# A change to a kernel

A Trainium2 kernel in raw Bass. Each change is traced through the code before it is run; then its result is given, and at the end why.

## The inputs

From the reference program:

~~~python
D_MODEL = 1024
BATCH = 1
SEQ = 512
DEPTH = 2
CHUNK = 64
QBLK = 128
POOL_WIDTH = D_MODEL
POOL_GROUPS = 4
POOL_GROUP = POOL_WIDTH // POOL_GROUPS
POOL_WINDOWS = (2, 4, 8, 16)
DIFF_QK_DIM = 128
DIFF_V_DIM = 2 * DIFF_QK_DIM
DIFF_HEADS = D_MODEL // DIFF_V_DIM
DIFF_QK_WIDTH = DIFF_HEADS * 2 * DIFF_QK_DIM
DIFF_V_WIDTH = DIFF_HEADS * DIFF_V_DIM
ROT_DIM = DIFF_QK_DIM // 4
ROPE_THETA = 500000.0
N_BRANCHES = 2
IN_WIDTH = POOL_WIDTH + 2 * DIFF_QK_WIDTH + DIFF_V_WIDTH + N_BRANCHES * D_MODEL
FFN_HIDDEN = -(-8 * D_MODEL // (3 * 256)) * 256
NORM_EPS = 1e-6
HEAD_DIM = 64
BRANCH_WIDTH = D_MODEL
N_BRANCH = 3
SSM_INNER = BRANCH_WIDTH
SSM_HEAD_DIM = 64
SSM_HEADS = SSM_INNER // SSM_HEAD_DIM
SSM_GROUPS = 4
SSM_HEADS_PER_GROUP = SSM_HEADS // SSM_GROUPS
SSM_STATE = 128
SSM_CONV_DIM = SSM_INNER + 2 * SSM_GROUPS * SSM_STATE
CONV_WIDTH = 4
SSD_CHUNK = 128
SWA_HEADS = BRANCH_WIDTH // HEAD_DIM
SWA_KV_HEADS = 4
SWA_GROUP = SWA_HEADS // SWA_KV_HEADS
def setup_inputs(seed=0):
    out = dict(first_inputs(seed))
    for name, value in second_inputs(seed + 1).items():
        if name != "x":
            out[name + "_2"] = value
    return out
def setup_inputs(seed=0):
    import zlib
    import numpy as np
    out = dict(_drawn_inputs(seed))
    spreads = {}
    factors = {'q_norm_g': 5.807,
     'k_norm_g': 5.933,
     'lam_k2': 4.165,
     'subln_g': 4.354,
     'pool_scale': 4.314,
     'norm2_g': 2.721,
     'conv_b_2': 41.787,
     'sinks_2': 64.0,
     'gate_bias_2': 15.19,
     'norm_w_2': 3.75,
     'd_skip_2': 64.0,
     'ssm_norm_w_2': 5.798,
     'f_bias_2': 64.0}
    for name, (base, spread) in spreads.items():
        noise = np.random.default_rng([zlib.crc32(name.encode()), seed]).standard_normal(out[name].shape)
        drawn = base * np.exp(spread * noise) if base else spread * noise
        out[name] = __import__('jax').numpy.asarray(drawn.astype(out[name].dtype))
    for name, factor in factors.items():
        out[name] = (out[name] * factor).astype(out[name].dtype)
    return out
~~~

## The kernel

This version passes the check below. Parts that the changes do not touch are left out, as marked.

~~~python
import math
from contextlib import ExitStack
import numpy as np
import concourse.bass as bass
from concourse import mybir
F32 = mybir.dt.float32
F32R = mybir.dt.float32r
I32 = mybir.dt.int32
ALU = mybir.AluOpType
ACT = mybir.ActivationFunctionType
AX = mybir.AxisListType
P = 128
D = 1024
S = 512
DEPTH = 2
KT = D // P
QB = S // P
FFN = 2816
FT = FFN // P
EPS = 1e-6
HEADS1 = 4
GROUPS = 4
UNITS = 16
WAVE = UNITS * P
W_POOL, W_POOLW, W_HEAD, W_OUT1, W_FFN, W_DOWN = 0, 8, 9, 25, 29, 51
# ... lines 26 to 28 left out
NWAVES = DEPTH * (N1 + N2)
P_N1, P_N2, P_PS, P_QG, P_KG, P_SUB, P_LAM, P_LINIT, P_LREST, NP1 = 0, 8, 16, 24, 25, 26, 28, 32, 33, 34
# ... lines 31 to 36 left out
FAR = 3.0e38
NEG = -1.0e30
# ... lines 39 to 44 stand in the diff
    c, k = divmod(u % UNITS, PAIRS)
    return 2 * c + k % 2, k // 2
# ... lines 47 to 68 left out
class Steps:
    def __init__(self, engine, sem, apart):
        self.engine, self.sem, self.apart, self.n, self.seen = engine, sem, apart, 0, 0
    def begin(self):
        assert self.seen == self.n
        self.apart(self.engine)
        self.engine.sem_clear(self.sem)
        self.n = self.seen = 0
    def __call__(self, instruction):
        instruction.then_inc(self.sem, 1)
        self.n += 1
    def done(self):
        self.engine.wait_ge(self.sem, self.n)
# ... lines 82 to 88 stand in the diff
            return stack.enter_context(nc.sbuf_tensor(name, shape, dt))
        def sem(name):
            return ctx.enter_context(nc.semaphore(name))
        psum = ctx.enter_context(nc.psum_tensor("banks", [P, 8, S], F32))
        def bank(n, m=1):
            return psum[:, n:n + m, :] if m > 1 else psum[:, n, :]
# ... lines 95 to 97 left out
        xhi = sb("xhi", [P, KT, S], F32R)
        xlo = sb("xlo", [P, KT, S], F32R)
        raw = [sb(f"raw{i}", [P, WAVE]) for i in range(2)]
# ... lines 101 to 107 left out
        wide_mask = sb("wide_mask", [P, C_C1 - C_WM2])
# ... lines 109 to 114 stand in the diff
            return wide_mask[:, S - w:S]
        big = ExitStack()
        yhi = sb("yhi", [P, KT, S], F32R, big)
        ylo = sb("ylo", [P, KT, S], F32R, big)
        merged = sb("merged", [P, KT, S], F32, big)
        sg = sb("sg", [P, KT, S], F32, big)
        mask_in = sg[:, 0, 0:P]
        t1 = ExitStack()
        pb = [sb(f"pb{i}", [P, 2, 16 + S], F32, t1) for i in range(3)]
# ... lines 124 to 138 left out
        second = ExitStack()
# ... lines 140 to 166 left out
        second.close()
        big.close()
        rot_k, swa_kv = q2[:, 3, :], v2[:, :, 128:256]
        swa_q, swa_v = (q2[:, 0:3, :], q3), (v2[:, :, 0:64], v2[:, :, 64:128])
# ... lines 171 to 176 stand in the diff
        ffn = ExitStack()
        hhi = sb("hhi", [P, FT, S], F32R, ffn)
        hlo = sb("hlo", [P, FT, S], F32R, ffn)
# ... lines 180 to 186 stand in the diff
        s_par_free = sem("s_par_free")
        raw_full = [sem(f"raw_full{i}") for i in range(2)]
        split = sem("split")
        wave_done = sem("wave_done")
        drained = [sem(f"drained{i}") for i in range(2)]
        act_own, dve_own = sem("act_own"), sem("dve_own")
        s_proj = [sem(f"projected_{b}") for b in "abc"]
        sems = {}
        def s(name):
            if name not in sems:
                sems[name] = sem(name)
            return sems[name]
        passed = {e.engine: sem("passed_" + n) for e, n in (
            (nc.tensor, "tensor"), (nc.scalar, "scalar"), (nc.vector, "vector"), (nc.gpsimd, "gpsimd"))}
        def apart(engine):
            engine.sem_inc(passed[engine.engine], 1)
# ... lines 203 to 213 stand in the diff
                for p in range(2):
                    sp.wait_ge(split, 2 * j + p - 1)
                    sp.dma_start(raw[p][:, :], weights[2 * j + p]).then_inc(raw_full[p], 16)
            sp.wait_ge(s("x_done"), 1)
            sp.dma_start(out, merged[:, :, :]).then_inc(s("stored"), 16)
            sp.wait_ge(s("stored"), 16)
        @block.gpsimd
        def _(pool):
            PART = WAVE // 4
            def split_wave(p, n):
                pool.wait_ge(raw_full[p], 8 * (n - p) + 16)
                apart(pool)
                def high(c):
                    w = slice(c * PART, (c + 1) * PART)
                    pool.tensor_scalar(whi[p][:, w], raw[p][:, w], 1.0, 1.0, ALU.mult, ALU.mult).then_inc(s("hi_written"), 1)
                def low(c):
                    w = slice(c * PART, (c + 1) * PART)
                    pool.wait_ge(s("hi_written"), 4 * n + c + 1)
                    return pool.tensor_tensor(wlo[p][:, w], raw[p][:, w], whi[p][:, w].bitcast(F32), ALU.subtract)
# ... lines 233 to 245 left out
        def _(pe):
            def start_wave(n, p, banks=True):
                pe.wait_ge(split, n + 1)
                if banks:
                    pe.wait_ge(drained[p], n - p + 2)
            def tile_product(dst, p, unit, hi, lo, ks, step=1, start=True, stop=True):
                for i, k in enumerate(ks):
                    w = slice((unit + i * step) * P, (unit + i * step + 1) * P)
                    last_k = i == len(ks) - 1
                    pe.matmul(dst, whi[p][:, w], hi[:, k, :], start=start and i == 0, stop=False)
                    pe.matmul(dst, whi[p][:, w], lo[:, k, :], start=False, stop=False)
                    mm = pe.matmul(dst, wlo[p][:, w], hi[:, k, :], start=False, stop=stop and last_k)
                return mm
            def wave_t(n, p, hi, lo, ready=None, first_bank=None, last_first=False):
                start_wave(n, p)
                first_bank = 2 * p if first_bank is None else first_bank
                if ready is None:
                    for f in range(2):
                        mm = tile_product(bank(first_bank + f), p, f * KT, hi, lo, range(KT))
                        if last_first and f == 0:
                            mm.then_inc(s("last_first"), 1)
                else:
                    for k in range(KT):
                        ready(k)
                        for f in range(2):
                            mm = tile_product(bank(first_bank + f), p, f * KT + k, hi, lo, [k],
                                              start=k == 0, stop=k == KT - 1)
                mm.then_inc(wave_done, 1)
# ... lines 274 to 299 left out
            def norm_sums(it, i, order):
                pe.wait_ge(s("norm_added"), 4 * it + i + 1)
                for b in range(QB):
                    mm = pe.matmul(psum[:, 4, b:b + 1], merged[:, order[i], b * P:(b + 1) * P], ones[:, 0:1],
                                   start=i == 0 and b == 0, stop=i == 3, skip_group_check=True)
                if i == 3:
                    mm.then_inc(s("norm_sums"), 1)
# ... lines 307 to 313 stand in the diff
                    if k % 2 == 0:
                        pe.wait_ge(s(name), 4 * L + k // 2 + 1)
                for i in range(4):
# ... lines 317 to 333 stand in the diff
                    pe.wait_ge(s("pooled"), 4 * L + g + 1)
                    if g >= 2:
                        pe.wait_ge(s("pool_read"), 4 * L + g - 1)
                    for f in range(2):
                        mm = tile_product(bank(4 + 2 * (g % 2) + f), 0, g * 4 + f * 2, yhi, ylo, (2 * g, 2 * g + 1))
# ... lines 339 to 341 left out
                mm.then_inc(wave_done, 1)
                pe.wait_ge(s_setup, 2)
                def tail(it, step):
                    if step == 0:
                        pe.wait_ge(s("o_added"), it + 1)
                        column_sums(psum[:, 4, 0:QB], sq4, [0]).then_inc(s("o_sums"), 1)
                    else:
                        pe.wait_ge(s("o_diag"), it + 1)
                        pe.matmul(bank(5), ones, sq4[:, 2, :], start=True, stop=True).then_inc(s("o_spread"), 1)
                def outputs_read(it):
                    pe.wait_ge(s("o_out"), it)
                def head(h, first):
# ... lines 354 to 432 left out
                    fill(1).then_inc(wave_done, 1)
                head(0, True)
# ... lines 435 to 445 stand in the diff
                    start_wave(base + W_DOWN + i, p, banks=False)
# ... lines 447 to 459 left out
                    mm.then_inc(wave_done, 1)
                down(0, 1, 2, start=True)
                pe.wait_ge(s("hidden"), FT * (L + 1))
                apart(pe)
                with pe.Fori(0, 4) as j:
                    down(2 * j + 1, 0, 4 * j + 4)
# ... lines 466 to 473 stand in the diff
                for p in range(2):
                    start_wave(base + p, p)
                    for k in range(KT):
                        if p == 0:
                            normed(L + 2 * DEPTH)(k)
                        mm = tile_product(bank(2 * p), p, k, xhi, xlo, [k], start=k == 0, stop=k == KT - 1)
                    mm.then_inc(wave_done, 1)
# ... lines 481 to 620 left out
                def swa_scores(k):
# ... lines 622 to 626 left out
                    r, hf = swa_unit(2 * k)
# ... lines 628 to 645 left out
                def swa_output(k):
                    g, m = divmod(k, SWA_PAIRS)
                    r, hf = swa_unit(2 * k)
# ... lines 649 to 795 left out
                output_waves(base + W_OUT2, 0, "merged2", L, L + 2 * DEPTH + 1, operand=(xhi, xlo))
            norm_spread(3 * DEPTH)
        @block.scalar
        def _(act):
# ... lines 800 to 805 stand in the diff
                        act.wait_ge(s("x_last"), output + 1)
                        act.activation(merged[:, t, :], x[:, t, :], ACT.Square).then_inc(s("last_squared"), 1)
                        act.wait_ge(s("x_pair"), 4 * it + i - 3)
                        act.activation(merged[:, t + 1, :], x[:, t + 1, :], ACT.Square).then_inc(s("norm_squared"), 1)
                        continue
# ... lines 811 to 834 stand in the diff
                act.activation(lamc[:, 2:4], psum[:, 4, 0:2], ACT.Exp).then_inc(s("lam_exp"), 1)
                act.wait_ge(s("phase1"), L + 1)
                apart(act)
                with act.Fori(0, HEADS1) as h:
                    it = L * HEADS1 + h
                    n = base + 4 * h + W_HEAD
                    for c, (b0, gain) in enumerate(((2, P_QG), (0, P_KG))):
                        act.wait_ge(wave_done, n + c + 1)
                        own.begin()
                        act.activation(sq4[:, 2 * c:2 * c + 2, :], bank(b0, 2), ACT.Square).then_inc(s("qk_squared"), 1)
# ... lines 845 to 860 left out
                    def turned_out(i):
                        act.wait_ge(s("turned1"), 4 * it + i + 1)
                        act.activation(at[:, 0:i + 1, i * P:(i + 1) * P],
                                       psum[:, 7, 0:(i + 1) * P].rearrange("p (j n) -> p j n", n=P),
                                       ACT.Copy).then_inc(s("turned_out1"), 1)
                    for i in range(QB):
# ... lines 867 to 869 left out
                        if i == 0:
                            act.wait_ge(wave_done, n + 3)
# ... lines 872 to 874 left out
                    act.activation(at[:, 0:2, :], bank(2, 2), ACT.Copy).then_inc(s("o_out"), 1)
                    act.wait_ge(s("o_out"), it + 1)
                    act.activation(sq4[:, 0:2, :], at[:, 0:2, :], ACT.Square).then_inc(s("o_squared"), 1)
                    act.wait_ge(wave_done, n + 4)
                    act.activation(qk[:, 0:2, :], bank(0, 2), ACT.Tanh, scale=0.5).then_inc(s("gate1"), 1)
# ... lines 880 to 888 stand in the diff
                        act.wait_ge(wave_done, n + 1)
# ... lines 890 to 896 stand in the diff
            act.dma_start(wide_mask[:, :], const[:, C_WM2:C_C1]).then_inc(s("rot2"), 16)
            with act.Fori(0, DEPTH) as L:
                base = L * N2 + DEPTH * N1
                act.wait_ge(s("x_out2"), L + 1)
                act.dma_start(par[:, 0:NP2], par2[L]).then_inc(s_par, 16)
                act.wait_ge(s_par, 16 * (L + DEPTH + 1))
# ... lines 903 to 1004 left out
                def swa_half_out(i):
# ... lines 1006 to 1009 left out
                    else:
                        act.wait_ge(wave_done, swa + w + 1)
# ... lines 1012 to 1015 left out
                    elif kind == "z":
                        act.activation(fox_y[g % 2][:, half, :], bank(b), ACT.Tanh, scale=0.5).then_inc(s("swa_z"), 1)
                    else:
                        f = 2 * g + half
# ... lines 1020 to 1026 stand in the diff
                act.wait_ge(wave_done, swa + 1)
                swa_kv_out(0, 2)
                swa_v_out(0)
                act.wait_ge(wave_done, swa + 2)
# ... lines 1031 to 1073 left out
                def half_out(w, half):
# ... lines 1075 to 1077 left out
                    else:
                        act.wait_ge(wave_done, n + 1)
# ... lines 1080 to 1082 left out
                    if kind == 0 and g < GROUPS:
                        act.activation(fox_y[g % 2][:, half, :], src, ACT.Tanh, scale=0.5).then_inc(s("fox_z"), 1)
# ... lines 1085 to 1088 left out
                    elif kind == 3:
                        act.activation(fox_v[to][:, 2 * half:2 * half + 2, :], src.rearrange("p (b n) -> p b n", b=2), ACT.Copy)\
                           .then_inc(drained[p], 1)
# ... lines 1092 to 1098 stand in the diff
                for k in range(STEPS):
# ... lines 1100 to 1115 left out
        def _(dve):
            own = Steps(dve, dve_own, apart)
            def rsqrt(b, n, scale):
                m, u, v, root = (psum[:, b, 64 + 16 * i:64 + 16 * i + n] for i in range(4))
                r = rstd[:, 0:n]
                own(dve.tensor_scalar(m, psum[:, b, 0:n], scale, EPS, ALU.mult, ALU.add))
                own.done()
                own(dve.tensor_scalar(r.bitcast(I32), m.bitcast(I32), -0.5, MAGIC, ALU.mult, ALU.add))
                for to in (r, r, root):
                    own.done()
                    own(dve.scalar_tensor_tensor(u, r, -0.5, m, ALU.mult, ALU.mult))
                    own.done()
                    own(dve.scalar_tensor_tensor(v, u, 1.0, r, ALU.mult, ALU.mult))
                    own.done()
                    own(dve.scalar_tensor_tensor(to, v, 1.5, r, ALU.add, ALU.mult))
                own.done()
                return root
            def diagonals(dst, root):
# ... lines 1134 to 1139 stand in the diff
                root = rsqrt(4, QB, 1.0 / D)
                diagonals(sg[:, 0, :], root).then_inc(s(name + "_diag"), 1)
                dve.wait_ge(s(name + "_spread"), it + 1)
                def low(t):
                    dve.wait_ge(s(name + "_hi"), KT * it + t + 1)
                    dve.tensor_tensor(xlo[:, t, :], merged[:, t, :], xhi[:, t, :].bitcast(F32), ALU.subtract)\
                       .then_inc(s(name + "_split"), 1)
                if last_norm(it):
                    for t in range(KT):
                        own(dve.scalar_tensor_tensor(merged[:, t, :], x[:, t, :], par[:, gain + t:gain + t + 1], bank(5),
                                                     ALU.mult, ALU.mult))
                    own.done()
                    return
                for t in range(KT):
                    dve.scalar_tensor_tensor(merged[:, t, :], x[:, t, :], par[:, gain + t:gain + t + 1], bank(5),
                                             ALU.mult, ALU.mult).then_inc(s(name + "_scaled"), 1)
                    if t >= 1:
                        dve.wait_ge(s(name + "_scaled"), KT * it + t)
                        low(t - 1)
                dve.wait_ge(s(name + "_scaled"), KT * it + KT)
                low(KT - 1)
            def add_squares(it, i, order):
                dve.wait_ge(s("norm_squared"), 4 * it + i + 1)
                dve.tensor_tensor(merged[:, order[i], :], merged[:, order[i], :], merged[:, order[i] + 1, :], ALU.add)\
                   .then_inc(s("norm_added"), 1)
            for first in drained:
# ... lines 1166 to 1184 stand in the diff
                                      ALU.mult, ALU.mult))
# ... lines 1186 to 1230 left out
                with dve.Fori(0, HEADS1) as h:
# ... lines 1232 to 1245 left out
                    root = rsqrt(6, 16, 1.0 / P)
# ... lines 1247 to 1255 left out
                    dve.nop().then_inc(s("k_ready"), 1)
# ... lines 1257 to 1263 stand in the diff
                    def combine(i):
# ... lines 1265 to 1272 left out
                        dve.scalar_tensor_tensor(pr[:, 0, w], pr[:, 0, w], rs[:, 2 * i:2 * i + 1], pr[:, 1, w],
                                                 ALU.mult, ALU.subtract).then_inc(s("weights1"), 1)
# ... lines 1275 to 1288 left out
                    root = rsqrt(4, QB, 1.0 / 256)
                    diagonals(sq4[:, 2, :], root).then_inc(s("o_diag"), 1)
# ... lines 1291 to 1295 left out
                    own(dve.tensor_tensor(merged[:, bass.ds(2 * h, 2), :], merged[:, bass.ds(2 * h, 2), :], at[:, 2:4, :], ALU.add))
                    own.done()
                    dve.nop().then_inc(s("head_done"), 1)
                    t = bass.ds(2 * h, 2)
# ... lines 1300 to 1311 stand in the diff
                            dve.wait_ge(s("last_squared"), output + 1)
                        else:
                            dve.tensor_tensor(x[:, t:t + 2, :], x[:, t:t + 2, :], bank(2 * p, 2), ALU.add)\
                               .then_inc(s("x_pair"), 1)
# ... lines 1316 to 1324 stand in the diff
                        dve.wait_ge(s("silu1"), m + 1)
                        own(dve.scalar_tensor_tensor(hg[:, p, :], hg[:, p, :], 1.0, bank(2 * p), ALU.add, ALU.mult))
                        own.done()
                        own(dve.scalar_tensor_tensor(hf[:, p, :], hg[:, p, :], 0.5, bank(2 * p + 1), ALU.mult, ALU.mult))
                        own.done()
                        dve.nop().then_inc(s("hid"), 1)
                        dve.nop().then_inc(drained[p], 2)
# ... lines 1332 to 1346 stand in the diff
            with dve.Fori(0, DEPTH) as L:
                base = L * N2 + DEPTH * N1
                dve.wait_ge(s_par, 16 * (L + DEPTH + 1))
                norm("norm", L + 2 * DEPTH, R_N)
# ... lines 1351 to 1356 left out
                for a, c in enumerate((R_DTB, R_FB)):
                    dve.wait_ge(wave_done, base + a + 1)
# ... lines 1359 to 1401 left out
                with dve.Fori(0, GROUPS) as g:
# ... lines 1403 to 1474 left out
                    def output(t):
# ... lines 1476 to 1503 left out
                    root = rsqrt(4, QB, 1.0 / 256)
# ... lines 1505 to 1531 left out
                def swa_rope(g, piece):
# ... lines 1533 to 1538 left out
                    dve.tensor_tensor(q, q, turned, ALU.add).then_inc(s("swa_roped"), 1)
                def swa_maxima(u):
# ... lines 1541 to 1547 stand in the diff
                                                     nsink[:, sink:sink + 1], ALU.add, ALU.min, st2[:, 1, c + b:c + b + 1]))
                    own.done()
# ... lines 1550 to 1562 left out
                def swa_use(i):
# ... lines 1564 to 1566 left out
                    elif kind == "z":
                        yg = fox_y[g % 2][:, half, :]
                        dve.wait_ge(s("swa_z"), 2 * (L * GROUPS + g) + half + 1)
                        dve.scalar_tensor_tensor(yg, yg, 1.0, bank(3 - i % 2), ALU.add, ALU.mult).then_inc(drained[w % 2], 1)
                def swa_gated(g):
                    yg = fox_y[g % 2]
                    p, count = swa_drained(SWA_HALVES.index((SWA_WAVES.index(("z", g)), "z", g, 1)))
                    dve.wait_ge(s("swa_outputs"), SWA_STEPS * L + SWA_PAIRS * (g + 1))
                    dve.wait_ge(drained[p], swa + count)
# ... lines 1576 to 1582 stand in the diff
                    swa_rope(0, piece)
# ... lines 1584 to 1615 left out
                def fox_maxima(u):
# ... lines 1617 to 1623 stand in the diff
                def fox_divide(u):
# ... lines 1625 to 1631 left out
                def fox_gate(g, half):
                    yg = fox_y[g % 2][:, half, :]
                    dve.wait_ge(s("fox_z"), 2 * (L * GROUPS + g) + half + 1)
                    dve.scalar_tensor_tensor(yg, yg, 1.0, bank(2 + half), ALU.add, ALU.mult).then_inc(drained[1], 1)
                def fox_gated(g):
                    yg = fox_y[g % 2]
                    dve.wait_ge(s("fox_outputs"), STEPS * L + PAIRS * (g + 1))
                    dve.wait_ge(drained[1], fox + 4 * g + 6)
# ... lines 1640 to 1646 stand in the diff
                for k in range(STEPS):
# ... lines 1648 to 1687 left out
def columns(v):
    return np.asarray(v).reshape(-1, P).T
# ... lines 1690 to 1697 left out
def halves(w):
    order = np.arange(w.shape[-1]).reshape(-1, 8, 16)[:, [0, 2, 1, 3, 4, 5, 6, 7]].reshape(-1)
# ... lines 1700 to 1754 left out
def params2(d):
# ... lines 1756 to 1760 left out
    for i in range(DEPTH):
        tables.append(np.concatenate([
# ... lines 1763 to 1769 left out
            columns(np.repeat(d["d_skip_2"][i], 64)),
            columns(d["ssm_norm_w_2"][i]),
# ... lines 1772 to 1777 stand in the diff
    c[:, C_ID:C_ID + P] = np.eye(P)
# ... lines 1779 to 1802 left out
def kernel(**inputs):
    import concourse.bacc as bacc
    from concourse.bass_utils import run_bass_kernel_spmd
    d = {name: np.asarray(value) for name, value in inputs.items()}
    waves = [w for i in range(DEPTH) for w in pack1(i, d)] + [w for i in range(DEPTH) for w in pack2(i, d)]
    arrays = {
        "weights": np.stack(waves),
# ... lines 1810 to 1815 stand in the diff
    args = [nc.dram_tensor(name, a.shape, F32, kind="ExternalInput").ap() for name, a in arrays.items()]
    out = nc.dram_tensor("out", (P, KT, S), F32, kind="ExternalOutput").ap()
    program(nc, *args, out)
    result = run_bass_kernel_spmd(nc, [arrays], core_ids=[0]).results[0]["out"]
    return np.asarray(result).transpose(1, 0, 2).reshape(D, S).T.reshape(1, S, D)
~~~

## The check

Each version is built for the chip and then run in the instruction-level simulator with its race detector on. The run must end, and the outputs must be finite and agree with the reference within bounds. A version can fail by a data race, a semaphore race, a deadlock, NaN or inf, wrong values, a read of memory that it has not written, or a refusal by the build. The simulator fills memory that was never written with NaN and refuses most reads of bytes that still belong to an earlier tile.

## Change 1, to the kernel above

~~~diff
--- before.py
+++ after.py
@@ -39,6 +39,8 @@
 MAGIC = 1597463007.0
 IN_ORDER = (0, 2, 4, 6)
 DOWN_ORDER = (4, 0, 2, 6)
+def tiles(order):
+    return [t + i for t in order for i in range(2)]
 PAIRS = 8
 STEPS = GROUPS * PAIRS
 def fox_unit(u):
@@ -82,7 +84,7 @@
         self.seen = self.n
     def done_before(self, last):
         self.engine.wait_ge(self.sem, self.n - last)
-def program(nc, weights, par1, par2, const, x_in, out, NWAVES=NWAVES):
+def program(nc, weights, par1, par2, const, norm_gains, x_in, out, NWAVES=NWAVES):
     ctx = ExitStack()
     with ctx:
         def sb(name, shape, dt=F32, stack=ctx):
@@ -109,6 +111,7 @@
         nsink = sb("nsink", [P, 64])
         rstd = sb("rstd", [P, 16])
         lamc = sb("lamc", [P, 64])
+        gains = sb("gains", [P, 64])
         ident = cst[:, C_ID:C_ID + P]
         ones = cst[:, C_ONE:C_ONE + P]
         def blocked(w):
@@ -171,6 +174,7 @@
         fox_q = (sg[:, 0:4, :], q2)
         fox_v = (sg[:, 4:6, :].rearrange("p a n -> p (a n)").rearrange("p (c n) -> p c n", c=QB), v2)
         fox_y = (yb2[:, 0:2, :], yb2[:, 2:4, :])
+        spread = sg[:, 7, :]
         cv = merged[:, 0:4, :]
         xdt = merged[:, 4:6, :].rearrange("p a n -> p (a n)").rearrange("p (c n) -> p c n", c=QB)
         dm = merged[:, 6:8, :]
@@ -180,7 +184,7 @@
         hg = sb("hg", [P, 2, S], F32, ffn)
         hf = sb("hf", [P, 2, S], F32, ffn)
         ffn.close()
-        s_x, s_const = sem("s_x"), sem("s_const")
+        s_x, s_const = [sem(f"s_x{i}") for i in range(2)], sem("s_const")
         s_masks, s_tables = sem("s_masks"), sem("s_tables")
         s_setup = sem("s_setup")
         s_par = sem("s_par")
@@ -203,11 +207,13 @@
         block = ctx.enter_context(nc.Block())
         @block.sync
         def _(sp):
-            sp.dma_start(x[:, :, :], x_in).then_inc(s_x, 16)
+            sp.dma_start(raw[0][:, :], weights[0]).then_inc(raw_full[0], 16)
+            sp.dma_start(gains[:, :], norm_gains).then_inc(s_x[0], 16)
+            for i, t in enumerate(DOWN_ORDER):
+                sp.dma_start(x[:, t:t + 2, :], x_in[:, t:t + 2, :]).then_inc(s_x[i // 2], 16)
             sp.dma_start(cst[:, :], const[:, 0:C_MT]).then_inc(s_const, 16)
+            sp.dma_start(raw[1][:, :], weights[1]).then_inc(raw_full[1], 16)
             sp.dma_start(mask_in, const[:, C_MT:C_WM1]).then_inc(s_masks, 16)
-            for p in range(2):
-                sp.dma_start(raw[p][:, :], weights[p]).then_inc(raw_full[p], 16)
             sp.dma_start(rot[:, :, :], const[:, C_C1:C_C2].rearrange("p (a n) -> p a n", a=2)).then_inc(s_tables, 16)
             sp.dma_start(wide_mask[:, 0:S], const[:, C_WM1:C_WM2]).then_inc(s_tables, 16)
             with sp.Fori(1, NWAVES // 2) as j:
@@ -307,7 +313,22 @@
             def norm_spread(it):
                 pe.wait_ge(s("norm_diag"), it + 1)
                 pe.matmul(bank(5), ones, sg[:, 0, :], start=True, stop=True).then_inc(s("norm_spread"), 1)
-            def output_waves(first, q, name, L, it, between=None, operand=(yhi, ylo)):
+            def raw_waves(it, n, p, order, between):
+                for w in range(2):
+                    start_wave(n + w, (p + w) % 2)
+                    for i, k in enumerate(range(KT) if w else order):
+                        if w == 0:
+                            pe.wait_ge(s("z_split"), KT * it + i + 1)
+                        for f in range(2):
+                            mm = tile_product(bank(2 * ((p + w) % 2) + f), (p + w) % 2, f * KT + k, xhi, xlo, [k],
+                                              start=i == 0, stop=i == KT - 1)
+                        if i == KT - 1:
+                            mm.then_inc(wave_done, 1)
+                        elif w == 1:
+                            mm.then_inc(s("z_read"), 1)
+                        if (w, i) in between:
+                            between[w, i]()
+            def output_waves(first, q, name, L, it, between=None, operand=(yhi, ylo), last=True):
                 def ready(k):
                     if between is not None and k in (1, 4):
                         between(k // 3)
@@ -317,17 +338,20 @@
                     wave_t(first + i, (q + i) % 2, *operand, ready if i == 0 else None, last_first=i == 3)
                     if i:
                         norm_sums(it, i - 1, IN_ORDER)
-                norm_sums(it, 3, IN_ORDER)
+                if last:
+                    norm_sums(it, 3, IN_ORDER)
             def normed(it):
                 return lambda k: pe.wait_ge(s("norm_split"), KT * it + k + 1)
             pe.wait_ge(s_const, 16)
-            for i in range(4):
-                norm_sums(0, i, IN_ORDER)
             with pe.Fori(0, DEPTH) as L:
                 base = L * N1
-                norm_spread(2 * L)
-                for g in range(4):
-                    wave_t(base + 2 * g, 0, xhi, xlo, normed(2 * L) if g == 0 else None)
+                def pool_sums(i):
+                    return lambda: norm_sums(2 * L, i, DOWN_ORDER)
+                raw_waves(2 * L, base, 0, tiles(DOWN_ORDER),
+                          {(0, 1): pool_sums(0), (0, 3): pool_sums(1), (0, 5): pool_sums(2), (0, 6): pool_sums(3),
+                           (1, 1): lambda: norm_spread(2 * L)})
+                for g in range(1, 4):
+                    wave_t(base + 2 * g, 0, xhi, xlo, normed(2 * L) if g == 1 else None)
                     wave_t(base + 2 * g + 1, 1, xhi, xlo)
                 start_wave(base + W_POOLW, 0, banks=False)
                 for g in range(4):
@@ -435,11 +459,13 @@
                 with pe.Fori(1, HEADS1) as h:
                     head(h, False)
                 outputs_read((L + 1) * HEADS1)
-                output_waves(base + W_OUT1, 1, "merged1", L, 2 * L + 1, lambda step: tail((L + 1) * HEADS1 - 1, step))
-                norm_spread(2 * L + 1)
-                wave_t(base + W_FFN, 1, xhi, xlo, normed(2 * L + 1))
-                wave_t(base + W_FFN + 1, 0, xhi, xlo)
-                with pe.Fori(1, FT // 2) as j:
+                output_waves(base + W_OUT1, 1, "merged1", L, 2 * L + 1, lambda step: tail((L + 1) * HEADS1 - 1, step),
+                             last=False)
+                raw_waves(2 * L + 1, base + W_FFN, 1, tiles(IN_ORDER),
+                          {(0, 3): lambda: norm_sums(2 * L + 1, 3, IN_ORDER), (0, 6): lambda: norm_spread(2 * L + 1)})
+                wave_t(base + W_FFN + 2, 1, xhi, xlo, normed(2 * L + 1))
+                wave_t(base + W_FFN + 3, 0, xhi, xlo)
+                with pe.Fori(2, FT // 2) as j:
                     wave_t(base + 2 * j + W_FFN, 1, xhi, xlo)
                     wave_t(base + 2 * j + W_FFN + 1, 0, xhi, xlo)
                 def down(i, p, k0, start=False, stop=False):
@@ -466,8 +492,8 @@
                     down(2 * j + 2, 1, 4 * j + 6)
                 down(9, 0, 20)
                 down(10, 1, 0, stop=True)
-                for i in range(4):
-                    norm_sums(2 * L + 2, i, DOWN_ORDER)
+            for i in range(4):
+                norm_sums(2 * DEPTH, i, DOWN_ORDER)
             with pe.Fori(0, DEPTH) as L:
                 base = L * N2 + DEPTH * N1
                 norm_spread(L + 2 * DEPTH)
@@ -800,6 +826,31 @@
             own = Steps(act, act_own, apart)
             def copy_hi(dst, src, name):
                 act.activation(dst, src, ACT.Copy).then_inc(s(name), 1)
+            def z_high(it, t):
+                act.activation(xhi[:, t, :], x[:, t, :], ACT.Copy, scale=gains[:, bass.ds(KT * it + t, 1)])\
+                   .then_inc(s("z_hi"), 1)
+            def raw_squares(it, order, output=None):
+                for i, t in enumerate(order):
+                    if output is not None and i == 3:
+                        act.wait_ge(s("x_last"), output + 1)
+                        act.activation(merged[:, t, :], x[:, t, :], ACT.Square).then_inc(s("last_squared"), 1)
+                        z_high(it, t)
+                        act.wait_ge(s("x_pair"), 4 * it + i - 3)
+                        act.activation(merged[:, t + 1, :], x[:, t + 1, :], ACT.Square).then_inc(s("norm_squared"), 1)
+                        z_high(it, t + 1)
+                        continue
+                    if isinstance(it, int):
+                        act.wait_ge(s_x[i // 2], 32 + 16 * (i < 2))
+                    else:
+                        act.wait_ge(s("x_pair"), 4 * it + i - 3)
+                    for f in range(2) if i < 3 else ():
+                        z_high(it, t + f)
+                    act.activation(merged[:, t:t + 2, :], x[:, t:t + 2, :], ACT.Square).then_inc(s("norm_squared"), 1)
+                    for f in range(2) if i == 3 else ():
+                        z_high(it, t + f)
+            def spread_out(it):
+                act.wait_ge(s("norm_spread"), it + 1)
+                act.activation(spread, bank(5), ACT.Copy).then_inc(s("spread_out"), 1)
             def squares(it, order, output=None):
                 for i, t in enumerate(order):
                     if output is not None and i == 3:
@@ -811,24 +862,32 @@
                     if not isinstance(it, int):
                         act.wait_ge(s("x_pair"), 4 * it + i - 3)
                     act.activation(merged[:, t:t + 2, :], x[:, t:t + 2, :], ACT.Square).then_inc(s("norm_squared"), 1)
-            def norm(name, it):
+            def norm(name, it, second=None):
                 for t in range(KT):
                     act.wait_ge(s(name + "_scaled"), KT * it + t + 1)
+                    if second is not None and t < KT - 1:
+                        act.wait_ge(s("z_read"), (KT - 1) * it + t + 1)
+                    elif second is not None:
+                        act.wait_ge(wave_done, second)
                     copy_hi(xhi[:, t, :], merged[:, t, :], name + "_hi")
-            act.wait_ge(s_x, 16)
-            squares(0, IN_ORDER)
+            raw_squares(0, DOWN_ORDER)
             with act.Fori(0, DEPTH) as L:
                 base = L * N1
                 act.wait_ge(s("x_out"), L + 1)
                 act.dma_start(par[:, 0:NP1], par1[L]).then_inc(s_par, 16)
                 act.wait_ge(s_par, 16 * (L + 1))
-                norm("norm", 2 * L)
+                spread_out(2 * L)
+                norm("norm", 2 * L, base + 2)
                 for g in range(4):
-                    act.wait_ge(wave_done, base + 2 * g + 1)
-                    act.wait_ge(s("pool_taken"), 4 * L + g + 1)
-                    act.activation(pb[0][:, :, 16:], bank(0, 2), ACT.Copy).then_inc(drained[0], 2)
-                    act.wait_ge(wave_done, base + 2 * g + 2)
-                    act.activation(sg[:, 2 * g:2 * g + 2, :], bank(2, 2), ACT.Tanh, scale=0.5).then_inc(drained[1], 2)
+                    if g:
+                        act.wait_ge(wave_done, base + 2 * g + 1)
+                        act.wait_ge(s("pool_taken"), 4 * L + g + 1)
+                        act.activation(pb[0][:, :, 16:], bank(0, 2), ACT.Copy).then_inc(drained[0], 2)
+                        act.wait_ge(wave_done, base + 2 * g + 2)
+                        act.activation(sg[:, 2 * g:2 * g + 2, :], bank(2, 2), ACT.Tanh, scale=0.5).then_inc(drained[1], 2)
+                    else:
+                        act.wait_ge(s("raw_scaled"), 3 * L + 1)
+                        act.activation(sg[:, 0:2, :], sg[:, 0:2, :], ACT.Tanh, scale=0.5)
                     act.wait_ge(s("pool_avg"), 4 * L + g + 1)
                     copy_hi(yhi[:, 2 * g:2 * g + 2, :], ppool[:, :, :], "pool_hi")
                 act.wait_ge(wave_done, base + W_HEAD)
@@ -880,9 +939,16 @@
                     act.wait_ge(s("head_done"), it + 1)
                     apart(act)
                     copy_hi(yhi[:, bass.ds(2 * h, 2), :], merged[:, bass.ds(2 * h, 2), :], "merged_hi")
-                squares(2 * L + 1, IN_ORDER, L)
-                norm("norm", 2 * L + 1)
-                with act.Fori(0, FT // 2) as j:
+                raw_squares(2 * L + 1, IN_ORDER, L)
+                spread_out(2 * L + 1)
+                norm("norm", 2 * L + 1, base + W_FFN + 2)
+                for q, p in enumerate((1, 0)):
+                    m = FT * L + q
+                    act.wait_ge(s("raw_scaled"), 3 * L + q + 2)
+                    act.activation(hg[:, p, :], hf[:, p, :], ACT.Tanh, scale=0.5).then_inc(s("silu1"), 1)
+                    act.wait_ge(s("hid"), m + 1)
+                    copy_hi(hhi[:, q, :], hf[:, p, :], "hid_hi")
+                with act.Fori(1, FT // 2) as j:
                     for q, p in enumerate((1, 0)):
                         n = base + 2 * j + W_FFN + q
                         m = FT * L + 2 * j + q
@@ -890,7 +956,7 @@
                         act.activation(hg[:, p, :], bank(2 * p), ACT.Tanh, scale=0.5).then_inc(s("silu1"), 1)
                         act.wait_ge(s("hid"), m + 1)
                         copy_hi(hhi[:, 2 * j + q, :], hf[:, p, :], "hid_hi")
-                squares(2 * L + 2, DOWN_ORDER)
+                raw_squares(2 * L + 2, DOWN_ORDER)
             act.wait_ge(s("x_out"), DEPTH + 1)
             act.dma_start(rot[:, :, :], const[:, C_C2:C_KEEP].rearrange("p (a n) -> p a n", a=2)).then_inc(s("rot2"), 16)
             act.dma_start(keep[:, :], const[0:16, C_KEEP:C_KEEP + S]).then_inc(s("rot2"), 16)
@@ -1020,7 +1086,7 @@
                         act.activation(sg[:, f, :], bank(b), ACT.Tanh, scale=0.5, bias=par[:, R_GB + 8 + f:R_GB + 9 + f])\
                            .then_inc(drained[w % 2], 1)
                 def swa_y_hi(g):
-                    act.wait_ge(s("swa_gated"), L * GROUPS + g + 1)
+                    act.wait_ge(s("y_gated"), 2 * L * GROUPS + g + 1)
                     copy_hi(yhi[:, 2 * g:2 * g + 2, :], fox_y[g % 2], "swa_hi")
                 act.wait_ge(s_proj[0], L + 1)
                 apart(act)
@@ -1092,7 +1158,7 @@
                     else:
                         act.activation(fox_q[to][:, 2 * kind - 2 + half, :], src, ACT.Copy).then_inc(drained[p], 1)
                 def fox_y_hi(g):
-                    act.wait_ge(s("fox_gated"), L * GROUPS + g + 1)
+                    act.wait_ge(s("y_gated"), (2 * L + 1) * GROUPS + g + 1)
                     copy_hi(yhi[:, 2 * g:2 * g + 2, :], fox_y[g % 2], "fox_hi")
                 fox_expo(0)
                 fox_expo(1)
@@ -1134,6 +1200,28 @@
                 return dve.tensor_tensor(dst.rearrange("p (b t) -> p b t", t=P),
                                          ident[:, None, :].to_broadcast([P, QB, P]),
                                          root[:, :, None].to_broadcast([P, QB, P]), ALU.mult)
+            def z_low(it, i, t):
+                dve.wait_ge(s("z_hi"), KT * it + i + 1)
+                dve.scalar_tensor_tensor(xlo[:, t, :], x[:, t, :], gains[:, bass.ds(KT * it + t, 1)],
+                                         xhi[:, t, :].bitcast(F32), ALU.mult, ALU.subtract).then_inc(s("z_split"), 1)
+            def raw_norm(it, between):
+                own.begin()
+                dve.wait_ge(s("norm_sums"), it + 1)
+                root = rsqrt(4, QB, 1.0 / D)
+                diagonals(sg[:, 0, :], root).then_inc(s("norm_diag"), 1)
+                dve.wait_ge(s("spread_out"), it + 1)
+                def low(t):
+                    dve.wait_ge(s("norm_hi"), KT * it + t + 1)
+                    dve.tensor_tensor(xlo[:, t, :], merged[:, t, :], xhi[:, t, :].bitcast(F32), ALU.subtract)\
+                       .then_inc(s("norm_split"), 1)
+                for t in range(KT):
+                    dve.scalar_tensor_tensor(merged[:, t, :], x[:, t, :], gains[:, bass.ds(KT * it + t, 1)], bank(5),
+                                             ALU.mult, ALU.mult).then_inc(s("norm_scaled"), 1)
+                    if t >= 1:
+                        low(t - 1)
+                    if t in between:
+                        between[t]()
+                low(KT - 1)
             def norm(name, it, gain):
                 own.begin()
                 dve.wait_ge(s(name + "_sums"), it + 1)
@@ -1166,19 +1254,36 @@
                 dve.sem_inc(first, 2)
             for first in (s("x_out"), s("x_out2"), s("pool_taken"), s("swa_read"), s("fox_read")):
                 dve.sem_inc(first, 1)
-            for i in range(4):
-                add_squares(0, i, IN_ORDER)
+            dve.wait_ge(s_x[0], 48)
+            for i, t in enumerate(DOWN_ORDER):
+                if i == 2:
+                    dve.wait_ge(s_x[1], 32)
+                for f in range(2):
+                    z_low(0, 2 * i + f, t + f)
+                add_squares(0, i, DOWN_ORDER)
             dve.wait_ge(s_const, 16)
             dve.tensor_copy(identr[:, :], ident).then_inc(s_setup, 1)
             dve.wait_ge(s_masks, 16)
             dve.tensor_copy(seg_mask[:, :], mask_in).then_inc(s_setup, 1)
             with dve.Fori(0, DEPTH) as L:
                 base = L * N1
-                dve.wait_ge(s_par, 16 * (L + 1))
-                norm("norm", 2 * L, P_N1)
+                def first_pool():
+                    dve.wait_ge(wave_done, base + 1)
+                    dve.wait_ge(s("pool_taken"), 4 * L + 1)
+                    dve.tensor_tensor(pb[0][:, :, 16:], bank(0, 2), spread[:, None, :].to_broadcast([P, 2, S]), ALU.mult)\
+                       .then_inc(drained[0], 2)
+                def first_gate():
+                    dve.wait_ge(wave_done, base + 2)
+                    own(dve.tensor_tensor(sg[:, 0:2, :], bank(2, 2), spread[:, None, :].to_broadcast([P, 2, S]), ALU.mult))
+                    own.done()
+                    dve.nop().then_inc(s("raw_scaled"), 1)
+                    dve.nop().then_inc(drained[1], 2)
+                raw_norm(2 * L, {3: first_pool})
                 own.begin()
+                first_gate()
                 for i in range(3):
                     own(dve.memset(pb[i][:, :, 0:16], 0.0))
+                dve.wait_ge(s_par, 16 * (L + 1))
                 own(dve.tensor_scalar(par[:, P_PS:P_PS + 8], par[:, P_PS:P_PS + 8], 0.5, None, ALU.mult))
                 own(dve.tensor_tensor(lamc[:, 0:2], par[:, P_LAM:P_LAM + 4:2], par[:, P_LAM + 1:P_LAM + 4:2], ALU.mult))
                 own(dve.tensor_scalar(par[:, P_SUB:P_SUB + 2], par[:, P_SUB:P_SUB + 2], par[:, P_LREST:P_LREST + 1], 0.5,
@@ -1257,7 +1362,7 @@
                     def maxi(u):
                         i, c = divmod(u, 2)
                         dve.wait_ge(s("scores1"), 8 * it + u + 1)
-                        dve.nop().then_inc(s("scores_seen"), 1)
+                        dve.nop().then_inc(passed[dve.engine], 1)
                         sc = psum[:, 4 + u % 3, 0:(i + 1) * P]
                         dve.tensor_tensor_reduce(sc, sc, blocked((i + 1) * P), rqs[:, 4 * c + i:4 * c + i + 1], FAR,
                                                  ALU.add, ALU.min, nm[:, u:u + 1]).then_inc(s("max1"), 1)
@@ -1300,12 +1405,14 @@
                     dve.wait_ge(s("merged_hi"), it + 1)
                     dve.tensor_tensor(ylo[:, t, :], merged[:, t, :], yhi[:, t, :].bitcast(F32), ALU.subtract)\
                        .then_inc(s("merged1"), 1)
-                def residual(first, q, it, output):
+                def residual(first, q, it, output, raw=False):
                     for i, t in enumerate(IN_ORDER):
                         p = (q + i) % 2
                         if i == 3:
                             dve.wait_ge(s("last_first"), output + 1)
                             dve.tensor_tensor(x[:, t, :], x[:, t, :], bank(2 * p), ALU.add).then_inc(s("x_last"), 1)
+                            if raw:
+                                z_low(it, 2 * i, t)
                         dve.wait_ge(wave_done, first + i + 1)
                         if i == 3:
                             dve.tensor_tensor(x[:, t + 1, :], x[:, t + 1, :], bank(2 * p + 1), ALU.add).then_inc(s("x_pair"), 1)
@@ -1316,9 +1423,32 @@
                         dve.wait_ge(s("x_pair"), 4 * it + i - 3)
                         dve.nop().then_inc(drained[p], 2)
                         add_squares(it, i, IN_ORDER)
-                residual(base + W_OUT1, 1, 2 * L + 1, L)
-                norm("norm", 2 * L + 1, P_N2)
-                with dve.Fori(0, FT // 2) as j:
+                        if raw:
+                            for f in range(2) if i < 3 else (1,):
+                                z_low(it, 2 * i + f, t + f)
+                residual(base + W_OUT1, 1, 2 * L + 1, L, raw=True)
+                up = sg[:, 5:7, :]
+                def first_hidden(q, p):
+                    dve.wait_ge(wave_done, base + W_FFN + q + 1)
+                    dve.tensor_tensor(hf[:, p, :], bank(2 * p), spread, ALU.mult).then_inc(s("raw_scaled"), 1)
+                    own(dve.tensor_tensor(up[:, p, :], bank(2 * p + 1), spread, ALU.mult))
+                    dve.wait_ge(s("raw_scaled"), 3 * L + q + 2)
+                    own.done()
+                    dve.nop().then_inc(drained[p], 2)
+                raw_norm(2 * L + 1, {3: lambda: first_hidden(0, 1)})
+                first_hidden(1, 0)
+                for q, p in enumerate((1, 0)):
+                    m = FT * L + q
+                    dve.wait_ge(s("silu1"), m + 1)
+                    own(dve.scalar_tensor_tensor(hg[:, p, :], hg[:, p, :], 1.0, hf[:, p, :], ALU.add, ALU.mult))
+                    own.done()
+                    own(dve.scalar_tensor_tensor(hf[:, p, :], hg[:, p, :], 0.5, up[:, p, :], ALU.mult, ALU.mult))
+                    own.done()
+                    dve.nop().then_inc(s("hid"), 1)
+                    dve.wait_ge(s("hid_hi"), m + 1)
+                    dve.tensor_tensor(hlo[:, q, :], hf[:, p, :], hhi[:, q, :].bitcast(F32), ALU.subtract)\
+                       .then_inc(s("hidden"), 1)
+                with dve.Fori(1, FT // 2) as j:
                     for q, p in enumerate((1, 0)):
                         m = FT * L + 2 * j + q
                         own.begin()
@@ -1332,15 +1462,28 @@
                         dve.wait_ge(s("hid_hi"), m + 1)
                         dve.tensor_tensor(hlo[:, 2 * j + q, :], hf[:, p, :], hhi[:, 2 * j + q, :].bitcast(F32),
                                           ALU.subtract).then_inc(s("hidden"), 1)
+                it = 2 * L + 2
+                def z_pair(i):
+                    for f in range(2):
+                        z_low(it, 2 * i + f, DOWN_ORDER[i] + f)
                 for i, t in enumerate(DOWN_ORDER):
                     if i < 3:
                         dve.wait_ge(s("down_pair"), 3 * L + i + 1)
                     else:
                         dve.wait_ge(wave_done, base + N1)
                     dve.tensor_tensor(x[:, t:t + 2, :], x[:, t:t + 2, :], bank(t, 2), ALU.add).then_inc(s("x_pair"), 1)
-                    add_squares(2 * L + 2, i, DOWN_ORDER)
-                dve.nop().then_inc(drained[0], 10)
-                dve.nop().then_inc(drained[1], 12)
+                    if i == 0:
+                        z_pair(0)
+                    elif i < 3:
+                        add_squares(it, i - 1, DOWN_ORDER)
+                        z_pair(i)
+                    if i == 2:
+                        dve.wait_ge(s("x_pair"), 4 * it - 1)
+                        dve.nop().then_inc(drained[0], 10)
+                        dve.nop().then_inc(drained[1], 12)
+                add_squares(it, 2, DOWN_ORDER)
+                add_squares(it, 3, DOWN_ORDER)
+                z_pair(3)
                 dve.nop().then_inc(s("x_out"), 1)
             dve.wait_ge(s("rot2"), 48)
             apart(dve)
@@ -1541,7 +1684,7 @@
                     g, c = u // 8, 2 * (u % 8)
                     sink = 4 * g + swa_unit(u)[0]
                     dve.wait_ge(s("swa_scores"), 2 * SWA_STEPS * L + u + 1)
-                    dve.nop().then_inc(s("scores_seen"), 1)
+                    dve.nop().then_inc(passed[dve.engine], 1)
                     for b, (lo, hi) in enumerate(swa_columns(u)):
                         sc = psum[:, 4 + u % 3, lo:hi]
                         own(dve.tensor_tensor_reduce(sc, sc, wide_mask[:, WM_SWA + 256 - (hi - lo):WM_SWA + 256], -0.125,
@@ -1576,7 +1719,7 @@
                     own(dve.scalar_tensor_tensor(yg, yg, 0.5, bank(0, 2), ALU.mult, ALU.mult))
                     own.done()
                     dve.nop().then_inc(s("swa_read"), 1)
-                    dve.nop().then_inc(s("swa_gated"), 1)
+                    dve.nop().then_inc(s("y_gated"), 1)
                 own.begin()
                 own(dve.tensor_scalar(nsink[:, 0:16], par[:, R_SINK:R_SINK + 16], -1.0, None, ALU.mult))
                 for piece in range(3):
@@ -1617,7 +1760,7 @@
                     w = (fox_unit(u)[1] + 1) * P
                     c = u % UNITS
                     dve.wait_ge(s("fox_scores"), 2 * STEPS * L + u + 1)
-                    dve.nop().then_inc(s("scores_seen"), 1)
+                    dve.nop().then_inc(passed[dve.engine], 1)
                     sc = psum[:, 4 + u % 3, 0:w]
                     dve.tensor_tensor_reduce(sc, sc, blocked(w), -0.125, FAR, ALU.add, ALU.min,
                                              st2[:, 1, c:c + 1]).then_inc(s("fox_max"), 1)
@@ -1640,7 +1783,7 @@
                     own(dve.scalar_tensor_tensor(yg, yg, 0.5, bank(0, 2), ALU.mult, ALU.mult))
                     own.done()
                     dve.nop().then_inc(s("fox_read"), 1)
-                    dve.nop().then_inc(s("fox_gated"), 1)
+                    dve.nop().then_inc(s("y_gated"), 1)
                 fox_pick(0)
                 fox_maxima(0)
                 fox_maxima(1)
@@ -1772,6 +1915,12 @@
             np.broadcast_to(d["sinks_2"][i][None], (P, 16)),
             columns(d["final_norm_w_2"])], 1))
     return np.stack(tables)
+def norm_gains(d):
+    out = np.zeros((P, 64), np.float32)
+    stages = [d[name][i] for i in range(DEPTH) for name in ("norm1_g", "norm2_g")] + [d["norm_w_2"][i] for i in range(DEPTH)]
+    for i, gain in enumerate(stages):
+        out[:, KT * i:KT * i + KT] = columns(gain)
+    return out
 def consts():
     c = np.zeros((P, NC_), np.float32)
     row, col = np.arange(P)[:, None], np.arange(P)[None]
@@ -1810,6 +1959,7 @@
         "par1": params1(d),
         "par2": params2(d),
         "const": consts(),
+        "norm_gains": norm_gains(d),
         "x_in": np.ascontiguousarray(d["x"][0].T.reshape(KT, P, S).transpose(1, 0, 2)),
     }
     nc = bacc.Bacc("TRN2", target_bir_lowering=False, num_devices=1, dynamic_dma_scratch_size=1024)
~~~

### Trace

1. The hunks, in diff order.
- `tiles(order)` expands pair starts into eight tiles.
- `program` gets the argument `norm_gains`, and SBUF gains `gains` [P,64] (256 B per partition).
- `spread` is `sg[:, 7, :]`.
- `s_x` becomes two semaphores.
- SP loads weights 0 first, then gains, x in four pairs, const and weights 1.
- PE: `raw_waves` multiplies unnormalised `gain*x` for two waves, with norm sums (bank 4) and spread (bank 5) between. The final `norm_sums` move into it or past the loop.
- ACT: `z_high`, `raw_squares`, `spread_out`; `norm` waits on `z_read`. Pool g=0 and FFN trip 0 are peeled.
- Phase 2: `swa_gated` and `fox_gated` merge into `y_gated`; in both phases `scores_seen` becomes `passed[...]`.
- DVE: `z_low`, `raw_norm`, `first_pool`, `first_gate`, `first_hidden`, reordered down residual.
- Host: `norm_gains` table and its array.

2. Input loads. `s_x[0]` gets gains plus x pairs 4 and 0, so 48. `s_x[1]` gets pairs 2 and 6, so 32. ACT waits `32 + 16 * (i < 2)`: 48 for i=0,1 and 32 for i=2,3. DVE waits 48, then 32 at i=2. Only full totals are waited; the Trainium skill on DMA warns that with two DMAs in flight on one semaphore a lower count can be filled by the other. The array order `weights, par1, par2, const, norm_gains, x_in` matches the signature.

3. Gain indices. Stages are norm1[0], norm2[0], norm1[1], norm2[1], then norm_w_2. `it = 2L` reads norm1[L] and `it = 2L+1` reads norm2[L]. The highest, it=4, uses columns 32..39, which are filled; the rest are zeros. For it=4 the raw product is never multiplied, because phase 2 `norm` rewrites xhi and xlo.

4. PE start, L=0. Wave 0 waits `z_split` 1..8. DVE supplies z_low 0,1, add 0, z_low 2,3, add 1, and so on. PE at (0,1) waits `norm_added` 1, at (0,3) 2, at (0,5) 3, at (0,6) 4. DVE reaches add 3 after z_low 7, which needs only ACT. At (1,1) `norm_spread` waits for `norm_diag`; DVE gives it after `norm_sums`, set at (0,6). No cycle.

5. Does ACT overwrite xhi while wave 1 still reads it? Wave 1 goes k=0..7 and increments `z_read` for i=0..6, seven per it. ACT waits `(KT-1)*it + t + 1` for t<7, then `wave_done` at `base + 2`, which is wave 1's own count. Wave 0 is earlier on PE and matmuls complete in order. xlo is written by `low(t)` only after `norm_hi`, behind the same wait.

6. `raw_norm` drops the wait on `norm_scaled` before `low`. ACT waits `norm_scaled` t+1 before the `norm_hi` increment that `low(t)` waits for, so merged[t] is complete. The order is transitive.

7. Drained counts. Wave n needs `n - p + 2`. Wave 2 (p=0) needs 4; the initial 2 plus `first_pool` 2 gives 4. Wave 3 needs `drained[1]` 4: `first_gate` gives it. In the FFN, wave 29 (p=1) needs 30, reached when wave 27 is drained at residual i=2. Wave 30 (p=0) needs 32, given at i=3. Wave 31 needs 32 from `first_hidden(0, 1)`. Neither raw wave depends on DVE draining the other, so `first_pool` waiting inside `raw_norm` at t=3 does not close a loop.

8. FFN sums. `output_waves(..., last=False)` leaves sum 3 for (0,3). DVE at i=3: `x_last`, z_low 6 waits `z_hi` 8it+7. ACT increments that after `x_last`, before waiting `x_pair`. DVE then needs wave 28 done, which PE issued before. PE at (0,3) then sees `norm_added`, and z_split 7 and 8 follow. `z_low` reads x just written by DVE; the chain `x_pair` or `x_last` to ACT to `z_hi` closes that read.

9. Down end. Per trip: add to x pair 0, z pair 0; pair 1, add 0, z pair 1; pair 2, add 1, z pair 2. Then `x_pair` 4it-1 is waited (4(it-1)+3, correct), so banks 4,5,0,1,2,3 have been read before the releases of 10 and 12. Could the next raw wave meet banks 6,7 still being read? It writes 0..3, bank 4 for sums and bank 5 for spread. Pool products use 6,7 only after DVE has passed. After the last L the sums at `2 * DEPTH` go to bank 4, behind `norm_added`.

10. Overlay. `big` closes before `ffn` opens, so if the latter starts at the freed base, hhi (45056 B) covers yhi, ylo and merged 0..5. hlo then begins at merged 6 and sg 0 is hlo[2]. `up` is hlo[7], hlo[8] and `spread` is hlo[9]. Trip 0 writes only hlo[0..1] and hhi[0..1]; hlo[7] is written at j=3, after `up` was used on the same engine. Writing `spread` in the next L follows `norm_spread`, after every down on PE. New xhi/xlo writes during the downs touch no hidden buffer, and the waves reading them are finished.

11. `sg` in pooling. `first_gate` writes sg 0:2 after `spread_out`, hence after PE read the diagonal. ACT overwrites sg 7 at g=3, after `raw_scaled`. The g=0 Tanh carries no increment: can its reader run early? The DVE reader is in left-out lines. The g=0 pooled product needs `pool_hi`, incremented by the next ACT instruction. The Trainium skill gives ScalarE a strict FIFO queue, and later gates pass through `drained[1]` as well. This is ordered if FIFO covers completion too, though it is the thinnest link.

12. pb[0] g=0 now comes from DVE with `drained[0]`, the only increment the ACT copy had, so any reader waiting on it still sees a completed write.

13. `first_hidden`: `raw_scaled` per L is 1+1+1, waits 3L+1, 3L+2, 3L+3. hf is overwritten only after `silu1`, when ACT has read it. hg and up are covered by `own.done`. Each sequence leaves seen equal to n, so the next `begin` assertion holds.

14. Operands. Each new tensor_tensor has one PSUM input plus `spread` in SBUF. The `raw_norm` product has bank 5 as its only PSUM tensor, and DVE reads it after `spread_out`, so ACT is not on that bank. Raw gate and up values times the per-token root equal the normalised ones, since the product is linear.

15. `y_gated`: per L, four swa then four fox increments, all on DVE; waits 2L·4+g+1 and (2L+1)·4+g+1 agree. `passed` has no printed waiter. A waiter on `scores_seen` in left-out lines cannot be excluded, but none is printed.

16. Weighing. No printed line gives a cycle, unordered access or wrong count. The riskiest new access is the overwrite of xhi/xlo under the second raw wave, closed by `act.wait_ge(s("z_read"), (KT - 1) * it + t + 1)` and `wave_done`. The residual doubt is the unincremented Tanh. The forecast is a pass.

Verdict before the run: it passes the check (chance of passing: 77 in 100).

### Result

The version passed the check. It also gave the right result on a Trainium2 chip.

## Why change 1 passed

A near version failed with a data race:

~~~text
RaceCondition: Single-core race (core 0)
READ(xhi) without proper synchronization with prior op WRITE(xhi) which is Activation instruction #18, but this READ is only synchronized with Activation instructions through #17.
Prior Instruction I-7453 : ACT Activation wait:S[z_read]>=R[Activation_tmp_7450] out=[dt.float32r@xhi_set+512:[[4096, 128], [1, 512]]] in=[dt.float32@merged_set+512:[[4096, 128], [1, 512]], 0, 1, 0] func=ActivationFunctionType.Copy  update:S[norm_hi]++1
[cut]
~~~

From that version to this one (the hunks that bear on the fault; 3 others are left out):

~~~diff
--- before.py
+++ after.py
@@ -317,5 +317,5 @@
                 for w in range(2):
                     start_wave(n + w, (p + w) % 2)
-                    for i, k in enumerate(order):
+                    for i, k in enumerate(range(KT) if w else order):
                         if w == 0:
                             pe.wait_ge(s("z_split"), KT * it + i + 1)
@@ -863,9 +863,9 @@
                         act.wait_ge(s("x_pair"), 4 * it + i - 3)
                     act.activation(merged[:, t:t + 2, :], x[:, t:t + 2, :], ACT.Square).then_inc(s("norm_squared"), 1)
-            def norm(name, it, order=range(KT), second=None):
-                for i, t in enumerate(order):
-                    act.wait_ge(s(name + "_scaled"), KT * it + i + 1)
-                    if second is not None and i < KT - 1:
-                        act.wait_ge(s("z_read"), (KT - 1) * it + i + 1)
+            def norm(name, it, second=None):
+                for t in range(KT):
+                    act.wait_ge(s(name + "_scaled"), KT * it + t + 1)
+                    if second is not None and t < KT - 1:
+                        act.wait_ge(s("z_read"), (KT - 1) * it + t + 1)
                     elif second is not None:
                         act.wait_ge(wave_done, second)
@@ -878,5 +878,5 @@
                 act.wait_ge(s_par, 16 * (L + 1))
                 spread_out(2 * L)
-                norm("norm", 2 * L, tiles(DOWN_ORDER), base + 2)
+                norm("norm", 2 * L, base + 2)
                 for g in range(4):
                     if g:
@@ -1211,16 +1211,15 @@
                 diagonals(sg[:, 0, :], root).then_inc(s("norm_diag"), 1)
                 dve.wait_ge(s("spread_out"), it + 1)
-                def low(i):
-                    t = order[i]
-                    dve.wait_ge(s("norm_hi"), KT * it + i + 1)
+                def low(t):
+                    dve.wait_ge(s("norm_hi"), KT * it + t + 1)
                     dve.tensor_tensor(xlo[:, t, :], merged[:, t, :], xhi[:, t, :].bitcast(F32), ALU.subtract)\
                        .then_inc(s("norm_split"), 1)
-                for i, t in enumerate(order):
+                for t in range(KT):
                     dve.scalar_tensor_tensor(merged[:, t, :], x[:, t, :], gains[:, bass.ds(KT * it + t, 1)], bank(5),
                                              ALU.mult, ALU.mult).then_inc(s("norm_scaled"), 1)
-                    if i >= 1:
-                        low(i - 1)
-                    if i in between:
-                        between[i]()
+                    if t >= 1:
+                        low(t - 1)
+                    if t in between:
+                        between[t]()
                 low(KT - 1)
             def norm(name, it, gain):
@@ -1280,5 +1279,5 @@
                     dve.nop().then_inc(s("raw_scaled"), 1)
                     dve.nop().then_inc(drained[1], 2)
-                raw_norm(2 * L, tiles(DOWN_ORDER), {3: first_pool})
+                raw_norm(2 * L, {3: first_pool})
                 own.begin()
                 first_gate()
~~~

The most fragile place is the wave after the two raw waves. `wave_t(base + 2 * g, 0, xhi, xlo, normed(2 * L) if g == 1 else None)` reads tiles in the order 0 to 7, and each read waits only for `norm_split` at `KT * it + k + 1`. This is a bare count. It stands for tile k only because ACT `norm` and DVE `raw_norm` both run `for t in range(KT)`. That rule comes from the code.

The near version passed `tiles(DOWN_ORDER)`, that is 4, 5, 0, 1, 2, 3, 6, 7. Count 2 then meant tiles 4 and 5, while PE read tile 1. Tile 0 was still covered: `drained[0]` comes from `first_pool`, after the third `low`, whose `norm_hi` wait covers 4, 5 and 0. Tile 1 was the fourth write. The message agrees: the write is `xhi_set+512`, tile 1, ACT #18, and the read is synchronized only through #17, likely tile 0. The message does not print the reader; likely it is this wave's matmul.

Natural order in the norm also needs natural order in the second raw wave, so that `z_read` count t+1 means tile t has been read. `range(KT) if w else order` supplies it.

The trace in hindsight. The forecast was right. Step 5 closed one half, the overwrite of xhi under wave 1, by pairing k=0..7 with `z_read`. The other half, whether `norm_split` count k+1 means tile k for wave 2, was never tested; step 6 checks only merged[t] before `low(t)`, and step 7 only the drained counts. The near version failed on that half.

Step 3 is false in "the rest are zeros": six stages fill columns 0..47, so 40..47 hold the second `norm_w_2` and only 48..63 are zero.

Step 14 is too broad in "Each new tensor_tensor has one PSUM input plus `spread` in SBUF". That holds for the scaling products in `first_pool`, `first_gate` and `first_hidden`. The added subtractions into `xlo` (in `raw_norm`) and `hlo` take both inputs from SBUF. No new `tensor_tensor` has two PSUM inputs, so the step's purpose stands.

Step 10 rests on an assumed allocation, step 11 on a left-out reader, step 15 on unprinted `scores_seen` waiters. The checker pass and the right chip result found no fault in them; the chip result alone does not prove the order in step 11.

To carry over. When a producer or a consumer of tiles is reordered under a counting semaphore, list both orders side by side and check that each count waited for names the tile then read or overwritten, for every consumer of that count.
